# A change to a kernel

A Trainium2 kernel in raw Bass. Each change is traced through the code before it is run; then its result is given, and at the end why.

## The inputs

From the reference program:

~~~python
D_MODEL = 1024
BATCH = 1
SEQ = 512
DEPTH = 2
N_MIXERS = 2
N_A_LAYERS = (DEPTH + 1) // 2
N_B_LAYERS = DEPTH // 2
HG_EXPAND = 128
HG_HEADS = D_MODEL // HG_EXPAND
HG_KDIM = HG_EXPAND
HG_VDIM = D_MODEL // HG_HEADS
HG_CHUNK = 32
ATT_HEAD_DIM = 128
ATT_HEADS = D_MODEL // ATT_HEAD_DIM
DILATED_GROUPS = ((128, 1), (512, 4), (2048, 16))
N_GROUPS = len(DILATED_GROUPS)
ATT_QKV_COLS = N_GROUPS * 3 * ATT_HEADS * ATT_HEAD_DIM
ROPE_THETA = 500000.0
ROPE_DIM = ATT_HEAD_DIM // 4
D_FF = -(-(8 * D_MODEL) // (3 * 256)) * 256
NORM_EPS = 1e-6
ATT_HEADS_2 = 8
ATT_KV_HEADS = 2
ATT_HEAD_DIM_2 = 64
ATT_GROUP = ATT_HEADS_2 // ATT_KV_HEADS
WINDOW = 128
ATT_BLOCK = 128
ROPE_DIM_2 = ATT_HEAD_DIM_2 // 4
M_HEADS = 4
M_QK_DIM = 64
M_V_DIM = 128
M_CHUNK = 64
D_FF_2 = 4 * D_MODEL
EPS = 1e-6
ATT_Q_W = ATT_HEADS_2 * ATT_HEAD_DIM_2
ATT_KV_W = ATT_KV_HEADS * ATT_HEAD_DIM_2
M_QK_W = M_HEADS * M_QK_DIM
M_V_W = M_HEADS * M_V_DIM
D_IN = sum(IN_WIDTHS)
def setup_inputs(seed=0):
    out = dict(first_inputs(seed))
    for name, value in second_inputs(seed + 1).items():
        if name != "x":
            out[name + "_2"] = value
    return out
def setup_inputs(seed=0):
    import zlib
    import numpy as np
    out = dict(_drawn_inputs(seed))
    spreads = {}
    factors = {'norm_mix_2': 6.487,
     'att_q_norm_2': 8.0,
     'att_k_norm_2': 8.0,
     'att_sinks_2': 34.363,
     'm_head_norm_2': 8.0,
     'norm_ffn_2': 3.713}
    for name, (base, spread) in spreads.items():
        noise = np.random.default_rng([zlib.crc32(name.encode()), seed]).standard_normal(out[name].shape)
        drawn = base * np.exp(spread * noise) if base else spread * noise
        out[name] = jnp.asarray(drawn.astype(out[name].dtype))
    for name, factor in factors.items():
        out[name] = (out[name] * factor).astype(out[name].dtype)
    return out
~~~

## The kernel

This version passes the check below. Parts that the changes do not touch are left out, as marked.

~~~python
import concourse.bass as bass
import numpy as np
from concourse import mybir
from contextlib import ExitStack
F32 = mybir.dt.float32
F32R = mybir.dt.float32r
BF16 = mybir.dt.bfloat16
U16 = mybir.dt.uint16
I32 = mybir.dt.int32
ACT = mybir.ActivationFunctionType
ALU = mybir.AluOpType
AX = mybir.AxisListType.X
P = 128
S = 512
D = 1024
KT = D // P
TB = S // P
# ... lines 18 to 20 left out
ATT_HEADS, GROUPS = 8, 3
# ... lines 22 to 25 left out
SW_HEADS, SW_DIM = 8, 64
M_HEADS, M_CHUNK, M_DK = 4, 64, 64
FF2 = 4096
Z = {"q_a": 0, "k_a": 512, "v_a": 640, "q_m": 768, "k_m": 1024, "v_m": 1280, "o_m": 1792, "if": 2304, "gate": 2312}
ADA_BLOCKS = 12
ADA_FIRST = 4
SLOTS = 3
def constants():
# ... lines 34 to 50 left out
    first = {k: np.asarray(v, np.float32) for k, v in f.items()}
# ... lines 52 to 106 left out
    def give(self, ins, sem, n=1):
# ... lines 108 to 114 left out
    plan, order = {}, []
# ... lines 116 to 118 left out
        plan[name] = dict(blocks=blocks, chunks=chunks, ktiles=ktiles, evictor=evictor)
# ... lines 120 to 143 left out
        g.update(c0=c, t0=t, inner0=inner, mine=freed[g["evictor"]], other=freed["dve" if g["evictor"] == "act" else "act"])
# ... lines 145 to 149 left out
def build(nc, a, out, where1, where2, where3, stop=None):
    plan, order, n_chunks = gemm_plan()
# ... lines 152 to 157 left out
    def sem(name):
        return ctx.enter_context(nc.semaphore(name))
    with ctx:
# ... lines 161 to 175 left out
        rstd, gbias = last_columns[:, 0:3 * TB].rearrange("p (a j) -> p a j", a=3), last_columns[0:M_HEADS, 12:16]
# ... lines 177 to 191 left out
        with ExitStack() as room:
            at_v = sb("at_v", [P, TB, GROUPS * D], F32, room)
            at_qk = sb("at_qk", [P, 2, 2 * GROUPS, S], F32, room)
        with ExitStack() as room:
            gate = sb("gate", [P, 16, S], F32, room)
            with ExitStack() as sub:
                z_km, z_vm = sb("z_km", [P, TB, 256], F32, sub), sb("z_vm", [P, TB, M_HEADS, P + 1], F32, sub)
                z_om, z_if = sb("z_om", [P, 4, S], F32, sub), sb("z_if", [M_HEADS, 2, S], F32, sub)
                srow = sb("srow", [M_HEADS, 8, 8], F32, sub)
                with ExitStack() as sub2:
                    z_q = sb("z_q", [P, 4, S], F32, sub2)
                    z_v = sb("z_v", [P, TB, P], F32, sub2)
                    sel_r, max_hi, max_lo = (sb(n, [M_HEADS, 512], F32R, sub2) for n in ("sel_r", "max_row_hi", "max_row_lo"))
                with ExitStack() as sub2:
                    m_state = sb("m_state", [P, 7, P + 1], F32, sub2)
                    sb("up_to_64_bytes", [M_HEADS, 8], F32, sub2)
                    decay_hi, decay_lo = (sb(n, [M_HEADS, 512], F32R, sub2) for n in ("decay_row_hi", "decay_row_lo"))
# ... lines 209 to 219 left out
        row = [cosT[0:M_HEADS, :], masks[0:M_HEADS, 2 * S:4 * S].bitcast(F32), sinT[0:M_HEADS, :],
               masks[0:M_HEADS, 0:2 * S].bitcast(F32)]
        mcol, sinks_neg = mod[:, 0:80], mod[:, 80:96]
        z_qm = yT[:, 6:8, :]
        G = ctx.enter_context(nc.psum_tensor("G", [P, 4, 512], F32))
        X = ctx.enter_context(nc.psum_tensor("X", [P, 4, 512], F32))
        s_raw = [sem(f"raw_landed{i}") for i in range(SLOTS)]
# ... lines 227 to 231 left out
        s_ada_first = [[sem(f"first_ada_landed{p}_{i}") for i in range(2)] for p in range(ADA_FIRST)]
# ... lines 233 to 250 left out
        ms = {k: sem("mlstm_" + k) for k in ("softplus", "rows", "rows_exp", "rows_upper", "rows_split", "columns", "columns_copied", "k_transposed", "k_copied", "exponents", "weights_exp",
# ... lines 252 to 264 left out
        flat = lambda t: t.rearrange("p a s -> p (a s)")
        x_view = flat(yT[:, :, :]).rearrange("p (b n) -> p b n", b=TB)
        Xf = flat(X[:, :, :])
        u_full = flat(n_tokens[:, :, :]).rearrange("p (k s) -> p k s", k=KT)
        out_view = X[:, 2:4, :].rearrange("p b (i c) -> p (b i) c", c=256)
        banks, banksf = (X, G), (Xf, flat(G[:, :, :]))
        LBC, HNG, MHN = 104, 112, 120
        NMIX, NFFN, QN, KN = 64, 80, 96, 98
# ... lines 273 to 278 stand in the diff
        def att_mask(i):
            lo = sum(sum(att_width(j)) + 32 * (j + 1) for j in range(i))
            return lo, lo + att_width(i)[0] + 64 * (i + 1)
        def att_start(t):
            return 18 + 12 * (t // TB) + 3 * (t % TB)
        def att_at(T, after):
            return [t for t in range(ATT_TILES) if att_start(t) + after == T]
# ... lines 286 to 309 left out
        def heads_at(T, after):
            return [h for h in range(M_HEADS) if head_start(h) + after == T]
# ... lines 312 to 320 left out
        ON_PE = {1: 2, 2: 2}
        first_raw = [t.rearrange("p (s k n) -> p s k n", s=2, k=4) for t in (flat(hg_q[:, :, :]), flat(hg_f[:, :, :]), flat(hg_v[:, :, :]), flat(hg_g[:, :, :]))]
# ... lines 323 to 335 left out
        def ada_index(name, b):
            first = {"ffn_in00": ADA_FIRST + 7, "ffn_out00": ADA_FIRST + 13, "ffn_in01": ADA_FIRST + 15}
            return first[name] + b if name in first and (name, b) != ("ffn_in00", 0) else None
        TAILS = {"hg_out": "ffn_in00", "ffn_out01": "at_v", "at_out": "ffn_in10", "ffn_out11": "z0",
                 "mo0": "ff_in00", "ff_out01": "z1", "mo1": "ff_in10"}
        HEADS = set(TAILS.values())
        half = [slice(0, 256), slice(256, 512)]
        def half_tile(hf, m):
            return G[:, 2 * hf + m // 2, (m % 2) * 256:(m % 2) * 256 + 256]
        def half_pair(hf, i):
            return G[:, 2 * hf + i, :].rearrange("p (m c) -> p m c", m=2)
        def fold(t):
            return t.rearrange("p (h c) -> p h c", h=2)
        def summed_tile(name, b, m):
            if name in HEADS and b == 0 and name != "at_v":
                return G[:, m // 2::2, (m % 2) * 256:(m % 2) * 256 + 256]
            return fold(G[:, m, :])
        def residual(name):
            return {"hg_out": 0, "ffn_out01": 16, "at_out": 32, "ffn_out11": 48}.get(name)
        def affine(name, k):
# ... lines 356 to 358 left out
            c0 = {"ffn_out11": NMIX, "mo0": NFFN, "ff_out01": NMIX + 8, "mo1": NFFN + 8}[name]
            return cols_b[:, c0 + k:c0 + k + 1], None
        def blocks(name):
            return range(plan[name]["blocks"])
        def slot_of(name, b, s):
            g = plan[name]
            return (g["c0"] + b * g["chunks"] + s) % SLOTS
# ... lines 366 to 374 stand in the diff
            if s < g["chunks"] - 1:
                eng.wait_ge(s_inner, g["inner0"] + b * (g["chunks"] - 1) + s + 1)
            else:
                eng.wait_ge(s_tile, g["t0"] + 4 * b + 4)
        def source(name, s, b, k0, k1):
            rows = lambda w: w.rearrange("(t p) n -> p t n", p=P)[:, k0:k1, :]
            one = lambda w, n=512, off=0: [(0, rows(w)[:, :, bass.ds(b * 512 + off, n)])]
            if name == "hg":
                kind, hf = HG[b]
                return [(0, rows(a["hgrn_w_in"][0])[:, :, bass.ds(D * "qfvg".index(kind) + 512 * hf, 512)])]
            if name == "hg_out":
                return one(a["hgrn_w_out"][0])
            if name == "at_out":
                return one(a["attn_w_out"][0])
            if name == "at_v":
                return [(0, rows(a["attn_w_in"][0])[:, :, (b // 2) * 3 * D + 2 * D + (b % 2) * 512:][:, :, 0:512])]
            if name.startswith("at_qk"):
                w, p = rows(a["attn_w_in"][0]).rearrange("p t (g i h n) -> p t g i h n", g=GROUPS, i=3, h=ATT_HEADS), int(name[-1])
                return [(P * m, w[:, :, (4 * b + m) // 2 % 3, m % 2, 2 * p + (4 * b + m) // 6, :]) for m in range(4)]
            if name.startswith("ffn_in"):
                l, base = int(name[-2]), int(name[-1]) * FF1_TILES[0] * P
                w = rows(a["ffn_w_in"][l])
                return [(256 * i, w[:, :, bass.ds(b * 256 + (i * FF1 + base), 256)]) for i in range(2)]
            if name.startswith("ffn_out"):
                return one(a["ffn_w_out"][int(name[-2])])
# ... lines 400 to 406 stand in the diff
            if name.startswith("mo"):
                return one(a["w_out_2"][int(name[-1])])
            if name.startswith("ff_in"):
                return one(a["w_ff1_2"][int(name[-2])], off=int(name[-1]) * 2048)
            return one(a["w_ff2_2"][int(name[-2])])
        def first_row_tile(name):
            if name.startswith("ffn_out"):
                return int(name[-1]) * FF1_TILES[0]
            return int(name[-1]) * 16 if name.startswith("ff_out") else 0
        block = ctx.enter_context(nc.Block())
        @block.sync
        def _(sp):
            def chunk(name, s, b):
# ... lines 420 to 426 stand in the diff
                    for i in range(2):
                        (_, src), = source(name, s, b, k0 + i * nk // 2, k0 + (i + 1) * nk // 2)
                        sp.dma_start(raw[slot][:, i * nk // 2:(i + 1) * nk // 2, 0:src.shape[-1]],
                                     src).then_inc(s_raw[slot], 16)
            sp.dma_start(con1[:, :], a["con1"]).then_inc(s_con1, 16)
            sp.dma_start(x_view, a["x"][0].rearrange("(b p) n -> p b n", p=P)).then_inc(s_x, 16)
            w = a["ada_w"][0].rearrange("(s k p) n -> s p k n", p=P, k=4)
            for p, b in enumerate(FIRST_ADA):
                for i in range(2):
                    sp.dma_start(first_raw[p][:, i, :, :], w[i][:, :, 512 * b:512 * b + 512]).then_inc(s_ada_first[p][i], 16)
                if p == 1:
                    chunk(order[0], 0, 0)
            chunk(order[0], 1, 0)
            chunk(order[0], 0, 1)
            sp.dma_start(mask32[:, :], a["con2"][:, where2["mask32"][0]:where2["mask32"][1]]).then_inc(s_in, 16)
            sp.dma_start(sinks[:, :], a["att_sinks_2"].rearrange("l h -> (l h)").partition_broadcast(P)).then_inc(s_in, 16)
            with nc.allow_non_contiguous_dma(reason="sixteen gate biases"):
                for l in range(2):
                    for i in range(2):
                        sp.dma_start(gbias[:, 2 * l + i:2 * l + i + 1],
                                     a["m_gate_bias_2"][l:l + 1, 4 * i:4 * i + 4].rearrange("o h -> h o")).then_inc(s_in, 16)
            for name in order:
                g = plan[name]
                if name == "at_v":
# ... lines 451 to 453 left out
                    sp.dma_start(flat(selk[:, :, :]), a["con2"][:, where2["selk"][0]:where2["selk"][1]]).then_inc(s_con, 16)
                    sp.dma_start(sinT[:, :].bitcast(I32), a["positions"][0].partition_broadcast(P)).then_inc(s_con, 16)
                if name in ("z0", "z1"):
                    if name == "z0":
                        sp.wait_ge(s_rope1, 1)
                    else:
                        sp.wait_ge(ms["decay"], M_HEADS)
                    sp.dma_start(cosT[:, :], a["con2"][:, where2["cos2"][0]:where2["cos2"][1]]).then_inc(s_con2, 16)
                    sp.dma_start(sinT[:, :], a["con2"][:, where2["sin2"][0]:where2["sin2"][1]]).then_inc(s_con2, 16)
                for b in blocks(name):
                    for s in range(g["chunks"]):
                        c = g["c0"] + b * g["chunks"] + s
                        if c < SLOTS:
                            continue
                        wait_used(sp, c - SLOTS)
                        chunk(name, s, b)
# ... lines 470 to 475 left out
        def _(pool):
            for l in range(2):
                w = a["ada_w"][l].rearrange("(s k p) n -> s p k n", p=P, k=4)
                def load(b):
                    for s in range(2):
                        pool.wait_ge(s_astep, b * 8 + (8 * ADA_BLOCKS * l - 8 + 4 * (s + 1)))
                        pool.dma_start(ada_raw[:, s, :, :], w[s][:, :, bass.ds(b * 512, 512)]).then_inc(s_ada[s], 16)
# ... lines 483 to 489 left out
        def _(act):
            n = Counts(act)
            sc = nc.scalar
            def split(name, b, s):
                g = plan[name]
                c = g["c0"] + b * g["chunks"] + s + 2
                if c >= n_chunks:
                    return
                slot = c % SLOTS
                act.wait_ge(s_raw[slot], landed(c))
                nk, w = extent(c)
                sc.copy(w_hi[slot][:, 0:nk, 0:w], raw[slot][:, 0:nk, 0:w]).then_inc(s_hi, 1)
# ... lines 502 to 510 left out
            def evicted(g, b, m, *instructions):
                act.wait_ge(s_tile, b * 4 + (g["t0"] + m + 1))
                for f in instructions[:-1]:
                    f()
                instructions[-1]().then_inc(s_free["act"], 1)
            def nothing(g, b):
                pass
            def pair_summed(g, hf, i):
                if hf == 0:
                    act.wait_ge(s_part, parts[0] + 2 * i + 2)
                else:
                    act.wait_ge(s_tile, g["t0"] + 4 + 2 * i + 2)
            parts = [0]
            def norm_tail(name):
                g = plan[name]
                s0 = g["chunks"] - 2
                c0, summed = residual(name), name.startswith("ffn_out")
# ... lines 528 to 672 left out
            rows = [(rows_b[0:64, :], a["norm_g"].rearrange("l q (c p) -> (l q c) p", p=P)),
# ... lines 674 to 690 left out
            def first_w(s):
                act.wait_ge(s_raw[s], 32)
                sc.copy(w_hi[s][:, :, :], raw[s][:, :, :]).then_inc(s_hi, 1)
# ... lines 694 to 697 left out
            for k in range(4, KT):
                n.take(st["normed_transposed"])
                sc.copy(tmp[:, k, :], G[:, k - 4, :]).then_inc(s_free["act"], 1)
# ... lines 701 to 775 left out
            def attention(T):
# ... lines 777 to 792 left out
                for t in att_at(T, 7):
                    if t % TB == TB - 1:
                        h = t // TB
                        act.wait_ge(at["output_transposed"], h + 1)
                        sc.copy(yT[:, h, :].rearrange("p (i a r) -> p i a r", i=TB, r=4), X[:, 3, :].rearrange("p (i r a) -> p i a r", i=TB, r=4)).then_inc(at["done"], 1)
# ... lines 798 to 821 left out
            def window_keys(T, l):
# ... lines 823 to 835 left out
                elif T == 24:
                    n.take(ws["k_spread"])
                    n.take(ws["q_scaled"])
                    n.give(sc.copy(tmp[:, 0:2, :], X[:, 0:2, :]), ws["k_ready"])
            def window(T, l):
                for u in win_at(T, 4):
                    n.take(ws["transposed"])
                    w = 2 * P * len(keys_of(u % 4))
                    n.give(sc.copy(win_pt[u % 2][:, 0:w], X[:, 2, 0:w]), ws["copied"])
                for u in win_at(T, 1):
                    c = 12 * (u % 2)
                    n.take(ws["maximum"])
                    for a_ in range(2):
                        sc.activation(win_p[u % 2][:, 256 * a_:256 * a_ + 256], X[:, a_, 0:256], ACT.Exp,
                                      bias=stat[:, c + 2 + a_:c + 3 + a_], scale=SW_DIM ** -0.5, accum_out=stat[:, c + 4 + a_:c + 5 + a_])
                    n.give(sc.activation(stat[:, c + 6:c + 8], stat[:, c + 6:c + 8], ACT.Exp), ws["weights"])
                for u in win_at(T, 6):
                    if u % 4 == 3:
                        n.take(ws["output"])
                        n.give(sc.copy(yT[:, u // 4, :], X[:, 3, :]), ws["done"])
            def m_gates(T):
                if T == 41:
                    act.wait_ge(s_free["act"], z_freed[0])
                    n.give(sc.activation(row[0], z_if[:, 1, :], ACT.Abs), s_act)
# ... lines 860 to 862 left out
                    n.give(sc.activation(row[0], row[0], ACT.Ln, bias=1.0), ms["softplus"])
                elif T == 51:
                    n.take(ms["rows"])
# ... lines 866 to 869 left out
                elif T == 53:
                    sc.copy(sel_r[:, :], sel4[0:M_HEADS, :])
                    n.give(sc.copy(max_hi[:, :], row[2]), ms["rows_upper"])
                elif T == 58:
                    n.own(ms["rows_exp"])
                    n.give(sc.copy(decay_hi[:, :], row[0]), ms["rows_upper"])
            z_freed = [0]
            def gate_sigmoids(T, l):
                if T == 64:
                    act.wait_ge(s_free["act"], plan[f"zg{l}"]["mine"] + 8)
                    n.give(sc.activation(z_om[:, :, :], z_om[:, :, :], ACT.Sigmoid), s_gate)
# ... lines 881 to 887 left out
            def mlstm(T):
                for pr in range(2):
                    if T == 61 + pr:
                        n.take(ms["k_transposed"])
                        n.give(sc.copy(tmp[:, (4, 6)[pr], :], X[:, 1 + pr, :]), ms["k_copied"])
                for h in heads_at(T, 1):
                    n.take(ms["exponents"])
                    for j in range(TB):
                        ins = sc.activation(tmp[:, (0, 5)[h % 2], blk(j)], X[:, 0, blk(j)], ACT.Exp, bias=mcol[:, 4 * j + h:4 * j + h + 1])
# ... lines 897 to 904 left out
            def z_ticks(l):
                z_freed[0] = plan[f"z{l}"]["mine"] + 20
                for T in range(8, Z_TICKS):
# ... lines 908 to 912 left out
                    if T == BR_TICK - 3:
                        act.wait_ge(s_inner, plan[f"zg{l}"]["inner0"] + plan[f"zg{l}"]["blocks"])
                        act.wait_ge(ws["done"], n.given[ws["done"]])
                        for k in range(4):
                            n.give(sc.copy(u_hi[:, k, :], yT[:, k, :]), s_uhi)
                    m_split(T)
                    ended = z_ended(T)
                    if ended is not None and ended[0] != "br":
# ... lines 921 to 928 left out
            def m_split(T):
                for k in M_SPLIT.get(T, ()):
                    n.take(ms["done"])
                    n.give(sc.copy(u_hi[:, k, :], yT[:, k, :]), s_uhi)
            def z_evict(l, kind, b, m):
                g = plan[f"{kind}{l}"]
                if kind == "zg":
                    evicted(g, b, m, lambda: sc.copy(gate[:, b * 4 + m, :], G[:, m, :]))
# ... lines 937 to 957 stand in the diff
                    hg_ticks()
                elif name in TAILS:
                    norm_tail(name)
                elif name.startswith("ffn_in"):
                    def gates(g, b):
                        for m in range(2):
                            act.wait_ge(s_tile, b * 4 + (g["t0"] + m + 1))
                            act.wait_ge(s_free["dve"], b * 4 + (g["mine"] - 1 + m))
                            sc.activation(fold(silu_g[:, m, :]), summed_tile(name, b, m), ACT.Silu).then_inc(s_silu, 1)
                        for m in range(2):
                            act.wait_ge(s_free["dve"], b * 4 + (g["mine"] + 3 + m))
                            sc.copy(hid_hi[:, b * 2 + m, :], hid_f[:, m, :]).then_inc(s_fhi, 1)
                    linear(name, gates)
                elif name.startswith("ffn_out"):
                    linear(name, nothing)
                elif name == "at_v":
                    linear(name, lambda g, b: [evicted(g, b, m, lambda: sc.copy(at_v[:, m, b * 512:b * 512 + 512], G[:, m, :])) for m in range(4)])
# ... lines 975 to 978 left out
                    n.give(sc.activation(cosT[:, :], tmp[:, 3, :], ACT.Sin, scale=-1.0, bias=float(np.pi / 2)), a2d)
                elif name.startswith("at_qk"):
# ... lines 981 to 985 left out
                elif name.startswith("z"):
                    n.take(d2a)
                    linear(name, lambda g, b: [evicted(g, b, m, lambda: sc.copy(fold(z_q[:, m, :]), summed_tile(name, b, m))) for m in range(4)], bs=range(1))
                    z_ticks(int(name[-1]))
                elif name.startswith("br"):
                    def mixed_hi(g, b):
                        for k in range(4 * (b - 2), 4 * (b - 1)) if b >= 2 else ():
                            n.take(d2a)
                            n.give(sc.copy(mx_hi[:, k, :], gate[:, k, :]), s_uhi)
                    linear(name, mixed_hi, bs=range(2, 4))
                elif name.startswith("ff_in"):
                    gff = n.at(s_ff)
                    def relu2(g, b):
                        def hi(m):
                            act.wait_ge(s_ff, b * 4 + (gff + 2 + m + 1))
                            sc.copy(ff_hi[:, b * 4 + m, :], sq_f[:, m % 2, :]).then_inc(s_fhi, 1)
                        for m in range(4):
                            act.wait_ge(s_ff, b * 4 + (gff + m + 1))
                            evicted(g, b, m, lambda: sc.activation(fold(relu_f[:, m % 2, :]), summed_tile(name, b, m), ACT.Relu))
# ... lines 1005 to 1011 left out
            for k in range(KT):
                act.wait_ge(s_back, k + 1)
                sc.copy(x_view[:, :, blk(k)], X[:, :, blk(k % 4)]).then_inc(s_res, 1)
        @block.vector
        def _(dve):
# ... lines 1017 to 1022 left out
            def split(name, b, s):
                g = plan[name]
                c = g["c0"] + b * g["chunks"] + s + 2
                if c >= n_chunks:
                    return
                slot = c % SLOTS
# ... lines 1029 to 1031 left out
            def linear(name, evict, after=None, bs=None):
                g = plan[name]
                for b in bs or blocks(name):
# ... lines 1035 to 1037 left out
                    if ada is not None:
                        ada_products(ada)
                    evict(g, b)
                    if ada is not None:
                        ada_add(ada)
                    split(name, b, g["chunks"] - 1)
                    if after is not None:
                        after(b)
            def evicted(g, b, m, f):
                dve.wait_ge(s_tile, b * 4 + (g["t0"] + m + 1))
                f().then_inc(s_free["dve"], 1)
            def nothing(g, b):
                pass
            def ada_products(i, parts=range(2)):
                acc = accs[:, i % 2, :]
                for s in parts:
# ... lines 1054 to 1062 left out
            def ada_add(i):
                dve.wait_ge(s_asum, i + 1)
                tt(mod[:, bass.ds(i * 4, 4)], X[:, 3, 0:4], cols_a[:, bass.ds(i * 4, 4)], ALU.add).then_inc(s_mod, 1)
            def first_products(p, ks):
                first = ON_PE.get(p, 0)
                for k in ks:
# ... lines 1069 to 1076 left out
                    ins.then_inc(s_astep, 1 + first if k == first else 1)
# ... lines 1078 to 1097 left out
            parts = [0]
            def boundary(name):
                g = plan[name]
                s0 = g["chunks"] - 2
                c0, summed = residual(name), name.startswith("ffn_out")
# ... lines 1103 to 1141 left out
                def y_summed(hf, i):
                    k = slice(4 + 2 * i, 6 + 2 * i)
                    if hf == 0:
                        dve.wait_ge(s_part, parts[0] + 2 * i + 2)
# ... lines 1146 to 1152 left out
                def added_sum(hf, i):
                    k = slice(4 + 2 * i, 6 + 2 * i)
                    if hf == 0:
                        dve.wait_ge(s_part, parts[0] + 2 * i + 2)
# ... lines 1157 to 1266 left out
            def mixing(l, q):
                m0, c0, g0 = 48 * l + 24 * q, 32 * l + 16 * q, 32 * l + 16 * q
# ... lines 1269 to 1425 left out
            def rotation(p, b, j, part):
# ... lines 1427 to 1430 left out
                if part == 0:
                    dve.wait_ge(s_free["act"], plan[f"at_qk{p}"]["mine"] + 4 * b + 2 * j + 2)
# ... lines 1433 to 1633 left out
            for name in order:
# ... lines 1635 to 1646 left out
                elif name.startswith("ffn_in"):
                    l, hf = int(name[-2]), int(name[-1])
                    fr, fhi, silu = n.at("fr"), n.at("fhi"), n.at("silu")
                    def product(g, b):
# ... lines 1651 to 1653 left out
                        for m in range(2):
                            dve.wait_ge(s_fr, b * 2 + (fr + 2))
                            evicted(g, b, 2 + m, lambda: tt(fold(hid_f[:, m, :]), fold(silu_g[:, m, :]), summed_tile(name, b, 2 + m), ALU.mult))
# ... lines 1657 to 1668 left out
                elif name.startswith("at_qk"):
# ... lines 1670 to 1674 left out
                elif name.startswith("z"):
                    n.give(v.memset(z_vm[:, :, :, P:P + 1], 1.0), d2a)
# ... lines 1677 to 1710 left out
        def _(pe):
            n = Counts(pe)
            mm, tr = nc.tensor.matmul, nc.tensor.transpose
            def linear(name, x_hi, x_lo, tiles=None, x0=lambda b: 0, after=None, tick=None):
                g = plan[name]
                for b in blocks(name):
# ... lines 1717 to 1722 left out
                    elif name.startswith("br") and b == 2:
                        last_k_apart(name, b, x_hi, x_lo, x0, tick)
                    else:
                        plain(name, b, x_hi, x_lo, tiles, x0, range(1 if name == "at_out" and b == 0 else 0, g["chunks"]), tick=tick)
                    ada = ada_index(name, b)
                    if ada is not None:
                        ada_sum(ada)
                    if after is not None:
                        after(b)
            OUT_TICKS = (97, 101, 104, 107)
            def plain(name, b, x_hi, x_lo, tiles, x0, chunks, ms=range(4), tick=None):
                g = plan[name]
                for s in chunks:
                    slot = slot_of(name, b, s)
                    pe.wait_ge(s_lo, b * g["chunks"] + (g["c0"] + s + 1))
                    nk = min(4, g["ktiles"] - 4 * s)
                    w, xs = (w_hi[slot], w_lo[slot]), (x_hi, x_lo)
                    for m in ms:
                        if tick is not None:
# ... lines 1742 to 1747 left out
                        spec = tiles(b, m) if tiles else None
                        last_k = g["ktiles"] - 1
                        for part in (spec if isinstance(spec, list) else [None]):
                            for k in range(nk):
                                kk = 4 * s + k
                                if m == 0 and name in operand and part in (None, (spec or [0])[0]):
                                    split_done, base = operand[name]
                                    pe.wait_ge(split_done, base + x0(b) + kk + 1)
# ... lines 1756 to 1763 stand in the diff
                                        tok, (c0, c1_), (o0, o1) = part
                                        ins = mm(G[:, m, o0:o1], tokens(xs[ix][:, kk, :], tok), w[iw][:, k, c0:c1_],
                                                 start=first, stop=last, skip_group_check=True)
                        if s == g["chunks"] - 1:
                            ins.then_inc(s_tile, 1)
                        elif m == 3:
                            ins.then_inc(s_inner, 1)
            def last_k_apart(name, b, x_hi, x_lo, x0, tick):
                g, slot = plan[name], slot_of(name, b, 0)
                w, xs = (w_hi[slot], w_lo[slot]), (x_hi, x_lo)
                split_done, base = operand[name]
                pe.wait_ge(s_lo, b + (g["c0"] + 1))
                def step(m, k):
                    if m == 0:
                        pe.wait_ge(split_done, base + x0(b) + k + 1)
                    for iw, ix in PASSES:
                        ins = mm(G[:, m, :], w[iw][:, k, blk(m)], xs[ix][:, x0(b) + k, :], start=(k, iw, ix) == (0, 0, 0), stop=(k, iw, ix) == (3, 1, 0),
                                 skip_group_check=True)
# ... lines 1782 to 1791 left out
            def half_step(name, hf, s, m, k, b, x_hi, x_lo):
                g, slot, kk = plan[name], slot_of(name, b, s), 4 * s + k
                w, xs = (w_hi[slot], w_lo[slot]), (x_hi, x_lo)
                for iw, ix in PASSES:
                    ins = mm(half_tile(hf, m), w[iw][:, k, m * P:m * P + P], xs[ix][:, kk, half[hf]],
                             start=m % 2 == 0 and kk == 0 and (iw, ix) == (0, 0), stop=kk == g["ktiles"] - 1 and (iw, ix) == (1, 0),
                             skip_group_check=True)
                return ins
            def tail(name, x_hi, x_lo):
                g = plan[name]
                s0 = g["chunks"] - 2
                kind = "s" if residual(name) is None else "f" if name.startswith("ffn_out") else "d"
                bank = 2 if kind == "s" else 0
                for s, hf in [(s, hf) for s in range(s0) for hf in range(2)]:
                    pe.wait_ge(s_lo, g["c0"] + g["chunks"] + s + 1)
# ... lines 1807 to 1813 left out
                for hf in range(2):
                    for s in (s0, s0 + 1):
                        if hf == 0:
                            pe.wait_ge(s_lo, g["c0"] + g["chunks"] + s + 1)
                        for m in range(4):
                            if s == 0 and m % 2 == 0:
                                pe.wait_ge(s_free["dve"], g["mine"] + 2 * hf + m // 2 + 1)
                            for k in range(min(4, g["ktiles"] - 4 * s)):
# ... lines 1822 to 1843 left out
            def column_sums(bank, sq, js, start):
                for j in js:
                    ins = mm(X[:, bank, j:j + 1], sq[:, blk(j)], ones[:, 0:1], start=start and j == 0, stop=True, skip_group_check=True)
# ... lines 1847 to 1877 left out
            def head(name, x_hi, x_lo, tiles):
# ... lines 1879 to 1883 left out
                for hf in range(2):
# ... lines 1885 to 1887 left out
                    for s in range(2):
                        if hf == 0:
                            pe.wait_ge(s_lo, g["c0"] + s + 1)
                        slot = slot_of(name, 0, s)
                        w, xs = (w_hi[slot], w_lo[slot]), (x_hi, x_lo)
                        for k in range(4):
                            kk = 4 * s + k
                            pe.wait_ge(s_u, base + 8 * hf + kk + 1)
# ... lines 1896 to 1939 left out
            def transposes(out_bank, src, count, sem_, dst0=0):
                for j in range(count):
                    ins = tr(out_bank[:, blk(dst0 + j)], src(j), ident)
                if sem_ is not None:
# ... lines 1944 to 1957 left out
            def first_block(x_hi, x_lo):
                def step(s, m, k):
                    w, xs = (w_hi[s], w_lo[s]), (x_hi, x_lo)
# ... lines 1961 to 2054 left out
            def attention(T):
# ... lines 2056 to 2063 left out
                for t in att_at(T, 0):
# ... lines 2065 to 2074 left out
                    for g in range(GROUPS):
                        c0, c1_ = (w0 + w1 * (g - 1), w0 + w1 * g) if g else (0, w0)
# ... lines 2077 to 2131 left out
            def window(T):
                for u in win_at(T, 5):
# ... lines 2134 to 2138 left out
                    for j, kb in enumerate(keys):
                        for a_ in range(2):
                            ins = mm(X[64 * a_:64 * a_ + 64, 3, blk(i)], z_v[:, kb, 64 * kv:64 * kv + 64], win_pt[u % 2][:, blk(a_ * len(keys) + j)],
                                     start=i == 0, stop=kb == i, skip_group_check=True, tile_position=(0, 64 * a_))
                    if i == 3:
                        n.give(ins, ws["output"])
                for u in win_at(T, 0):
# ... lines 2146 to 2152 left out
                    for a_ in range(2):
                        mm(X[:, a_, 0:256], identb, mk("sw", 256 if i else 0, 512 if i else 256), start=True, stop=False, skip_group_check=True)
                    for a_ in range(2):
                        r = slice(64 * a_, 64 * a_ + 64)
                        ins = mm(X[:, a_, 0 if i else P:256], z_q[r, t, blk(i)], tmp[r, kv, lo:(i + 1) * P],
                                 start=False, stop=True, skip_group_check=True)
                    n.give(ins, ws["scores"])
                for u in win_at(T, 3):
                    cur = (0, 1) if u % 4 else (1,)
                    n.take(ws["normalized"])
                    for j, c in enumerate([2 * a_ + k for a_ in range(2) for k in cur]):
                        ins = tr(X[:, 2, blk(j)], win_p[u % 2][:, blk(c)], ident)
                    n.give(ins, ws["transposed"])
            def gate_columns(T):
                if T != 59:
                    return
                gi = z_if[:, 0, :]
                n.take(ms["rows_exp"])
                n.take(ws["weights"])
                for j in range(TB):
                    mm(X[:, 0, 4 * j:4 * j + 4], gi[:, blk(j)], ident[0:4, 0:4], start=j == 0, stop=True, skip_group_check=True)
                    mm(X[:, 0, 16 + 4 * j:20 + 4 * j], row[1][:, blk(j)], ident[0:4, 0:4], start=False, stop=True, skip_group_check=True)
                    mm(X[:, 0, 64 + 4 * j:68 + 4 * j], row[3][:, blk(j)], ident[0:4, 0:4], start=False, stop=True, skip_group_check=True)
                for h in range(M_HEADS):
                    ins = mm(X[:, 0, 32 + 8 * h:40 + 8 * h], sel4[0:4, blk(h)], srow[:, 6, :], start=False, stop=True, skip_group_check=True)
                n.give(ins, ms["columns"])
            def mlstm(T):
# ... lines 2180 to 2185 left out
                for h in heads_at(T, 4):
# ... lines 2187 to 2189 left out
                    for j in range(TB):
                        mm(out_view[:, j, 0:P + 1], W[:, blk(j)], z_vm[:, j, h, :], start=j % 2 == 0, stop=False, skip_group_check=True)
                    for c in range(1, 8):
                        r = slice(64 * (c % 2), 64 * (c % 2) + 64)
                        ins = mm(out_view[r, c // 2, 0:P + 1], qs[:, 64 * c:64 * c + 64], m_state[:, c - 1, :],
                                 start=False, stop=c == 7, skip_group_check=True)
                    n.give(ins, ms["output"])
                for h in heads_at(T, 0):
# ... lines 2198 to 2201 left out
                    mm(X[:, 0, :], identb, mk("ml", 0, 512), start=True, stop=False)
                    if h == 0:
                        n.take(ms["rows_split"])
                    mm(X[:, 0, :], sel, max_hi[:, :], start=False, stop=False)
                    n.give(mm(X[:, 0, :], sel, max_lo[:, :], start=False, stop=True), ms["exponents"])
                    n.take(ms["q_alone"])
                    for j in range(TB):
                        ins = mm(X[:, 1, blk(j)], tmp[:, (4, 6)[pr], blk(j)], tmp[:, 1, blk(j)], start=True, stop=True, skip_group_check=True)
                    n.give(ins, ms["scores"])
                for h in heads_at(T, 1):
# ... lines 2212 to 2214 left out
                    mm(X[:, 0, :], sel_r[:, blk(h)], decay_hi[:, :], start=True, stop=False)
                    n.give(mm(X[:, 0, :], sel_r[:, blk(h)], decay_lo[:, :], start=False, stop=True), ms["decay"])
                for h in heads_at(T, 2):
# ... lines 2218 to 2222 left out
                    for c in range(7):
                        r = slice(64 * (c % 2), 64 * (c % 2) + 64)
                        bank, i = m_bank(c)
                        ins = mm(X[:, bank, (P + 1) * i:(P + 1) * (i + 1)], tmp[r, 3, blk(c // 2)], z_vm[r, c // 2, h, :],
                                 start=True, stop=True, skip_group_check=True)
# ... lines 2228 to 2234 left out
            def u_ready():
                operand[name] = (s_u, n.at(s_u))
                n.skip(s_u, KT * (2 if name in HEADS else 1))
            n.skip(s_fr, 2)
            fr = [0]
            def token_tiles(b, m):
                return [(m, (0, 512), (0, 512))]
# ... lines 2242 to 2256 stand in the diff
                    pe.wait_ge(s_res, k)
                for j in range(TB):
                    ins = tr(X[:, j, blk(k % 4)], hT[:, k, blk(j)], ident)
                ins.then_inc(s_back, 1)
            def result_tick(t):
                k = {24: 0, 25: 1, 26: 2, 27: 3, 30: 4, 31: 5}.get(t)
                if k is not None:
                    result_tile(k)
            for name in order:
# ... lines 2266 to 2273 left out
                elif name.startswith("ffn_in"):
# ... lines 2275 to 2285 left out
                elif name.startswith("at_qk"):
# ... lines 2287 to 2297 left out
                elif name.startswith("br"):
                    u_ready()
                    linear(name, u_hi, u_lo, x0=lambda b: 0 if b < 2 else 4, tick=lambda t: z_steps(BR_TICK + t) if t <= 8 else None)
# ... lines 2301 to 2315 left out
NAMES = ["x", "c", "positions", "ada_w", "ada_b", "norm_g", "hgrn_w_in", "hgrn_lower_bounds", "hgrn_norm_g",
         "hgrn_w_out", "attn_w_in", "attn_w_out", "ffn_w_in", "ffn_w_out", "norm_mix_2", "w_in_2", "att_q_norm_2",
         "att_k_norm_2", "att_sinks_2", "m_gate_bias_2", "m_head_norm_2", "w_att_branch_2", "w_m_branch_2",
         "w_out_2", "norm_ffn_2", "w_ff1_2", "w_ff2_2"]
def make(nc, inputs, stop=None):
    first, second, m = constants()
    con1, where1 = pack(first)
# ... lines 2323 to 2339 left out
~~~

## The check

Each version is built for the chip and then run in the instruction-level simulator with its race detector on. The run must end, and the outputs must be finite and agree with the reference within bounds. A version can fail by a data race, a semaphore race, a deadlock, NaN or inf, wrong values, a read of memory that it has not written, or a refusal by the build. The simulator fills memory that was never written with NaN and refuses most reads of bytes that still belong to an earlier tile.

## Change 1, to the kernel above

~~~diff
--- before.py
+++ after.py
@@ -273,6 +273,9 @@
         A1, C1, A2, C2 = 0, 8, 16, 24
         blk = lambda j: slice(j * P, (j + 1) * P)
         PASSES = ((0, 0), (0, 1), (1, 0))
+        z_run = lambda *parts: [(sum(n for _, n in parts[:i]), first, n) for i, (first, n) in enumerate(parts)]
+        Z_COLUMNS = (z_run((Z["q_a"], 512)), z_run((Z["k_a"], P), (Z["o_m"], P), (Z["q_m"], 256)), z_run((Z["k_m"], 512)),
+                     z_run((Z["v_m"] + 256, 256), (Z["v_a"], P)), z_run((Z["o_m"] + P, 3 * P + 2 * M_HEADS)))
         ATT_TILES, ATT_TICKS = ATT_HEADS * TB, 24
         def att_width(i):
             return (256 if i else P), 32 * (i + 1)
@@ -366,9 +369,14 @@
         where_chunk = [(name, b, s) for name in order for b in range(plan[name]["blocks"]) for s in range(plan[name]["chunks"])]
         def extent(c):
             name, b, s = where_chunk[c]
-            return min(4, plan[name]["ktiles"] - 4 * s), 264 if name in ("z0", "z1") and b == 4 else 512
+            return min(4, plan[name]["ktiles"] - 4 * s), sum(n for _, _, n in Z_COLUMNS[b]) if name in ("z0", "z1") else 512
         def landed(c):
-            return sum(64 if where_chunk[e][0].startswith("at_qk") else 32 for e in range(c % SLOTS, c + 1, SLOTS))
+            return sum(16 * transfers(where_chunk[e]) for e in range(c % SLOTS, c + 1, SLOTS))
+        def transfers(chunk):
+            name, b, s = chunk
+            if name in ("z0", "z1"):
+                return max(2, len(Z_COLUMNS[b]))
+            return 4 if name.startswith("at_qk") else 2
         def wait_used(eng, c):
             name, b, s = where_chunk[c]
             g = plan[name]
@@ -400,7 +408,8 @@
             if name.startswith("zg"):
                 return one(a["w_in_2"][int(name[-1])], off=Z["gate"])
             if name.startswith("z"):
-                return one(a["w_in_2"][int(name[-1])], n=512 if b < 4 else 264)
+                w = rows(a["w_in_2"][int(name[-1])])
+                return [(at_, w[:, :, first:first + n]) for at_, first, n in Z_COLUMNS[b]]
             if name.startswith("br"):
                 w = a["w_att_branch_2" if b < 2 else "w_m_branch_2"][int(name[-1])]
                 return [(0, rows(w)[:, :, (b % 2) * 512:(b % 2) * 512 + 512])]
@@ -420,7 +429,7 @@
                 g = plan[name]
                 nk, k0 = min(4, g["ktiles"] - 4 * s), first_row_tile(name) + 4 * s
                 slot = slot_of(name, b, s)
-                if name.startswith(("at_qk", "ffn_in")):
+                if name.startswith(("at_qk", "ffn_in")) or name in ("z0", "z1") and len(Z_COLUMNS[b]) > 1:
                     for col, src in source(name, s, b, k0, k0 + nk):
                         sp.dma_start(raw[slot][:, 0:nk, col:col + src.shape[-1]], src).then_inc(s_raw[slot], 16)
                 else:
@@ -937,21 +946,20 @@
                 elif b == 1 and m == 0:
                     evicted(g, b, 0, lambda: sc.copy(z_k[:, 0, :], G[:, 0, :]))
                 elif b == 1 and m == 1:
-                    evicted(g, b, 1, lambda: sc.copy(flat(z_v[:, :, :]), G[:, 1, :]))
+                    evicted(g, b, 1, lambda: sc.copy(z_om[:, 0, :], G[:, 1, :]))
                 elif b == 1:
                     evicted(g, b, m, lambda: sc.copy(z_qm[:, m - 2, :], G[:, m, :]))
                 elif b == 2:
                     evicted(g, b, m, lambda: sc.copy(z_km[:, m, :], G[:, m, 0:256]),
                             lambda: sc.copy(z_vm[:, m, 0:2, 0:P], G[:, m, 256:512].rearrange("p (h d) -> p h d", h=2)))
-                elif b == 3 and m < 2:
-                    evicted(g, b, m, *[lambda j=j: sc.copy(z_vm[:, 2 * m + j, 2:4, 0:P], G[:, m, 256 * j:256 * j + 256].rearrange("p (h d) -> p h d", h=2))
-                                       for j in range(2)])
                 elif b == 3:
-                    evicted(g, b, m, lambda: sc.copy(z_om[:, m - 2, :], G[:, m, :]))
-                elif m < 2:
-                    evicted(g, b, m, lambda: sc.copy(z_om[:, 2 + m, :], G[:, m, :]))
+                    evicted(g, b, m, lambda: sc.copy(z_vm[:, m, 2:4, 0:P], G[:, m, 0:256].rearrange("p (h d) -> p h d", h=2)),
+                            lambda: sc.copy(z_v[:, m, :], G[:, m, 256:256 + P]))
+                elif m < 3:
+                    evicted(g, b, m, lambda: sc.copy(z_om[:, 1 + m, :], G[:, m, :]))
                 else:
-                    evicted(g, b, m, lambda: sc.activation(z_if[:, m - 2, :], G[0:4, m, :], ACT.Identity, bias=gbias[:, 2 * l + m - 2:2 * l + m - 1]))
+                    evicted(g, b, m, *[lambda i=i: sc.activation(z_if[:, i, :], G[32 * i:32 * i + 4, m, :], ACT.Identity, bias=gbias[:, 2 * l + i:2 * l + i + 1])
+                                       for i in range(2)])
             for name in order:
                 l = int(name[-2]) if name.startswith(("ffn", "ff_")) else 0
                 if name == "hg":
@@ -1756,8 +1764,11 @@
                                 for iw, ix in PASSES:
                                     first = kk == 0 and (iw, ix) == (0, 0) and (part is None or part is spec[0])
                                     last = kk == last_k and (iw, ix) == (1, 0)
-                                    if part is None:
-                                        c0, c1_ = spec or (m * P, m * P + P)
+                                    if spec == "gates":
+                                        ins = mm(G[0:64, m, :], gate_rows(w[iw], k), xs[ix][:, x0(b) + kk, :], start=first, stop=last,
+                                                 skip_group_check=True)
+                                    elif part is None:
+                                        c0, c1_ = m * P, m * P + P
                                         ins = mm(G[0:c1_ - c0, m, :], w[iw][:, k, c0:c1_], xs[ix][:, x0(b) + kk, :],
                                                  start=first, stop=last, skip_group_check=True)
                                     else:
@@ -2242,15 +2253,15 @@
             def value_tiles(b, m):
                 return [(m if b < 2 else slice(m, S, 4), (0, 512), (0, 512))]
             def z_tiles(b, m):
-                if b == 1 and m == 1:
-                    return [(j, (P, 2 * P), (j * P, (j + 1) * P)) for j in range(TB)]
                 if b == 2:
                     return [(m, (0, 512), (0, 512))]
-                if b == 3 and m < 2:
-                    return [(2 * m + j, (0, 256), (256 * j, 256 * j + 256)) for j in range(2)]
-                if b == 4 and m >= 2:
-                    return (256 + 4 * (m - 2), 260 + 4 * (m - 2))
-                return None
+                if b == 3:
+                    return [(m, (0, 3 * P), (0, 3 * P))]
+                return "gates" if (b, m) == (4, 3) else None
+            def gate_rows(w, k):
+                x = w[:, k, 3 * P:3 * P + 64].rearrange("p (a c) -> p a c", a=2)
+                print(x, x.tensor, x.offset, x.ap); print(bass.AP.__doc__)
+                return bass.AP(x.tensor, x.offset, [x.ap[0], [M_HEADS, 2], x.ap[2]])
             def result_tile(k):
                 pe.wait_ge(s_free["dve"], plan[order[-1]]["mine"] + k + 1)
                 if k:
~~~

### Trace

1. Hunks in order.
 - `z_run`/`Z_COLUMNS`: five column layouts for the z blocks.
 - `extent`, `landed`, `transfers`: z widths and the `s_raw` counts.
 - `source`: z returns a list of (column, slice).
 - `chunk`: z blocks with several runs take the list branch.
 - `z_evict`: new targets for `z_om`, `z_v`, `z_vm` and `z_if`, all from G.
 - `plain`: a `"gates"` spec writing `G[0:64, m, :]`.
 - `z_tiles` and `gate_rows`: new specs, a hand-built access pattern and two host prints.

2. Layout by numbers. With q_a 0, k_a 512, v_a 640, q_m 768, k_m 1024, v_m 1280, o_m 1792, if 2304:
 - Block 0 is 0..511 at column 0.
 - Block 1 is 512..639 at 0, 1792..1919 at 128, and 768..1023 at 256.
 - Block 2 is 1024..1535. This holds k_m (256) and the first 256 of v_m.
 - Block 3 is 1536..1791 at 0 and 640..767 at 256, 384 wide.
 - Block 4 is 1920..2311, 392 wide: three output-gate tiles and eight gate columns.

 Every column from 0 to 2311 appears once. Widths 512, 512, 512, 384 and 392 are what `extent` gives.

3. Do DMA increments match `landed`? Block 1 has three runs, so three DMAs and 48. Block 3 has two runs, so 32. Blocks 0, 2 and 4 have one run, so `len(Z_COLUMNS[b]) > 1` is false and the halving branch issues two DMAs, 32, equal to `max(2, 1)`. There `(_, src), =` unpacks exactly one pair. at_qk keeps 64 and the rest 32, so `first_w`'s wait for 32 stands. Each wait is the total through its own chunk, and `wait_used(sp, c - SLOTS)` holds back the next load of that slot. The counts agree.

4. Block 1 eviction. m=0 gives columns 0..127 to `z_k`, m=1 gives 128..255 to `z_om[:, 0, :]`, and m=2,3 give q_m. `z_tiles` returns None for block 1, so `c0, c1_ = m * P, m * P + P` matches. `z_om[:, 0, :]` is now written two blocks earlier. Could its bytes still be in use? It sits in the same nest as `z_km` and `z_vm`. Layer 0's reader of it finishes before br0 ends, whose output feeds mo0 and the ff layers, and z1 depends on those through its operand. Other views over those bytes are declared in lines left out, so that part cannot be checked further.

5. Block 3. The spec is `[(m, (0, 3 * P), (0, 3 * P))]`: `tokens(..., m)` is stationary and 384 columns move into `G[:, m, 0:384]`, 1536 bytes, inside one 2 KiB bank. The group starts with `part is spec[0]`, true for the single part. Evicted are `G[:, m, 0:256]` into heads 2 and 3 of `z_vm`, and `G[:, m, 256:384]` into `z_v[:, m, :]`, 128 wide. One `s_free` increment per m remains, because `evicted` attaches it to the last instruction only.

6. Is `z_v` late for its reader? It was written whole in block 1; now token block m arrives in block 3. With two chunks of four m per block, if a tick is one m, block 3's last chunk is ticks 28 to 31. Window keys finish preparation at T=24, and the output matmul for unit u comes five ticks after its start, following the ACT copy at offset four that gives `ws["copied"]`. ACT queues are strict FIFO, as the Trainium skill's PSUM page states, so a copy issued after the eviction puts the eviction before the increment. `win_at` and PE lines 2134 to 2138 are left out, so the exact ticks stay unseen. No printed line shows the reader ahead of the writer.

7. Block 4, m=0..2: columns 0..383 go to `z_om[:, 1..3, :]`. Together with block 1 all four tiles are written before the sigmoid at T=64. At m=3 the spec is `"gates"`: `isinstance(spec, list)` is false, so part is None. The guard `(spec or [0])[0]` is evaluated only at m == 0, so the string is not indexed there. Removing the tuple spec loses its only printed producer, the old block 4 line.

8. `gate_rows`: x is [128, 2, 32] from column 384, and the second step is replaced by 4. Row r < 32 reads column 384+r; row 32+r reads 388+r. So partitions 0..3 hold gate columns 384..387, and 32..35 hold 388..391. The last column read is 388+31 = 419, below 512, in the same partition row, so nothing runs out of the tensor.

9. Columns 392..419 are not loaded for block 4. Were they ever written? For s=0 the slot was last used three chunks earlier by block 2, s=1, 512 wide. For s=1 it was block 3, s=0, 384 wide, and before that block 2, s=0, 512 wide. They therefore hold old finite weights in a live tensor, ordered before PE by the earlier split counts. Each stationary column affects only its own output partition, so junk reaches G partitions 8..31 and 36..63, which no eviction reads.

10. PSUM state. The first pass uses `start=first`. For M=64 it clears bank 3's bits over partitions 0..63 and later passes accumulate there. On s=1, `kk` is at least 4, so no second start occurs. The `s_tile` increment is on the last matmul of m=3.

11. Gate eviction reads `G[0:4]` and `G[32:36]`, each starting at a quadrant boundary, with biases `2*l+0` and `2*l+1` on partitions 0..3. The outputs are `z_if[:, 0]` and `z_if[:, 1]`, the same as before. Both precede the one increment, and `m_gates` waits for `mine + 20`. The Trainium skill does not bar a ScalarE input from starting in another quadrant than its output.

12. Is the hand-built operand legal? Dim 0 is kept as `x.ap[0]`, and later dims are element steps along the partition, which the skill's SBUF page requires; the overlap is in a read. The constructor is given tensor, offset and [step, count] pairs, the fields an access pattern contains. The two prints run on the host and emit nothing, but they show the call was being explored, and a constructor or shape refusal there cannot be excluded.

13. Weighing. Columns, transfer counts, eviction targets and PSUM groups all close. The riskiest new access is the overlapping stationary read, closed for memory by 419 < 512 and by the earlier 512-wide splits. Open are the builder's acceptance of that pattern and the unseen window tick. No fault follows from printed lines, so a pass is forecast narrowly, with a refusal by the build as the main alternative.

Verdict before the run: it passes the check (chance of passing: 52 in 100).

### Result

The version was refused by the build.

~~~text
AssertionError: matmul: the stationary operand (lhsT) lowers to [[2048, 128], [4, 2], [1, 32]], which must be a [K, M] pattern with exactly one free dimension (got 3 dims including the partition dim); slice or rearrange lhsT so its free dims merge (the compiler back end: "RHS AP can only have one free dimension")
  line 1718, in build: @block.tensor
  line 2308, in _: linear(name, u_hi, u_lo, z_tiles, tick=z_steps)
  line 1734, in linear: plain(name, b, x_hi, x_lo, tiles, x0, range(1 if name == "at_out" and b == 0 else 0, g["chunks"]), tick=tick)
  line 1768, in plain: ins = mm(G[0:64, m, :], gate_rows(w[iw], k), xs[ix][:, x0(b) + kk, :], start=first, stop=last,
~~~

## Trying a fix

The build refuses the stationary operand at line 1768: [[2048, 128], [4, 2], [1, 32]] has 128 partitions and two free dims, while one is allowed. `gate_rows` sets it off with `[M_HEADS, 2]`: row r reads column 384 + r, row 32 + r reads 388 + r. A step of 4 over runs of 32 cannot merge into one step. A repair must supply 64 columns at step 1 with the second gate's four columns 32 after the first's. The load can lay them out: 416 columns from 1920 put 2304..2307 at 384..387, and a run of 32 from 2308 starts at 416. Mending `Z_COLUMNS` keeps one matmul per pass and the shared eviction. The surplus columns, up to 2339, are gate weights, present since `gate` spans sixteen tiles from 2312. No other printed operand is built by hand; the prints go too.

~~~diff
--- before.py
+++ after.py
@@ -276,5 +276,5 @@
         z_run = lambda *parts: [(sum(n for _, n in parts[:i]), first, n) for i, (first, n) in enumerate(parts)]
         Z_COLUMNS = (z_run((Z["q_a"], 512)), z_run((Z["k_a"], P), (Z["o_m"], P), (Z["q_m"], 256)), z_run((Z["k_m"], 512)),
-                     z_run((Z["v_m"] + 256, 256), (Z["v_a"], P)), z_run((Z["o_m"] + P, 3 * P + 2 * M_HEADS)))
+                     z_run((Z["v_m"] + 256, 256), (Z["v_a"], P)), z_run((Z["o_m"] + P, 3 * P + 32), (Z["if"] + M_HEADS, 32)))
         ATT_TILES, ATT_TICKS = ATT_HEADS * TB, 24
         def att_width(i):
@@ -1765,9 +1765,6 @@
                                     first = kk == 0 and (iw, ix) == (0, 0) and (part is None or part is spec[0])
                                     last = kk == last_k and (iw, ix) == (1, 0)
-                                    if spec == "gates":
-                                        ins = mm(G[0:64, m, :], gate_rows(w[iw], k), xs[ix][:, x0(b) + kk, :], start=first, stop=last,
-                                                 skip_group_check=True)
-                                    elif part is None:
-                                        c0, c1_ = m * P, m * P + P
+                                    if part is None:
+                                        c0, c1_ = spec or (m * P, m * P + P)
                                         ins = mm(G[0:c1_ - c0, m, :], w[iw][:, k, c0:c1_], xs[ix][:, x0(b) + kk, :],
                                                  start=first, stop=last, skip_group_check=True)
@@ -2258,9 +2255,5 @@
                 if b == 3:
                     return [(m, (0, 3 * P), (0, 3 * P))]
-                return "gates" if (b, m) == (4, 3) else None
-            def gate_rows(w, k):
-                x = w[:, k, 3 * P:3 * P + 64].rearrange("p (a c) -> p a c", a=2)
-                print(x, x.tensor, x.offset, x.ap); print(bass.AP.__doc__)
-                return bass.AP(x.tensor, x.offset, [x.ap[0], [M_HEADS, 2], x.ap[2]])
+                return (3 * P, 3 * P + 64) if (b, m) == (4, 3) else None
             def result_tile(k):
                 pe.wait_ge(s_free["dve"], plan[order[-1]]["mine"] + k + 1)
~~~

The stationary slice becomes columns 384..447 at step 1, one free dim of 64, into `G[0:64, 3, :]`. Block 4 now has two runs, so `chunk` issues two DMAs and `transfers` still gives 2, or 32. `extent` gives 448, so every column read is loaded and split. New risks are the 128-byte DMA runs, and faults the build had hidden: the eviction from partition 32 into partition 0, and the unseen window tick for `z_v`. These keep the forecast moderate. Chance of passing: 72 in 100.

The patched version passed the check.

The run confirms that the build accepts the one-run operand and that the outputs agree, with both gate groups still in one matmul per pass; the patched version was not run on a chip. The patch cures the fault and gives up a lean load: 448 columns in block 4 against 392. "every column read is loaded and split" rests for `w_lo` on DVE split lines left out. The sentence "A repair must supply 64 columns at step 1" is too strong: two matmuls per pass, each on one run of columns, one into `G[0:4, 3, :]` and one into `G[32:36, 3, :]`, would also give every stationary operand one free dim. The layout is needed only to keep both gate groups in one matmul. No other printed place needs mending.

## Why change 1 failed

The rule comes from the builder, which also quotes the compiler back end: outside the DoubleRow modes, the free dims of a matmul's stationary operand must merge into one, so here the outer step, 4, would have had to equal the inner step times the inner count, 32. Before the change, the tuple spec sliced `w[iw][:, k, c0:c1_]`, which has one free dim whatever the bounds, and each gate group had a tile of its own.

On a chip. The build refuses this version, so no program exists and nothing reaches a chip.

The trace in hindsight. Step 12 went wrong. It asked "Is the hand-built operand legal?" and answered from the rule of the Trainium skill's SBUF page on the partition dim and the element steps. That settles where the bytes are read, not how many free dims a stationary operand may have. The step left a refusal open, and step 13 still forecast a pass.

The printed lines gave a warning: the stationary operands that can be seen whole, such as `w[iw][:, k, c0:c1_]`, have one free dim, and the one from `gate_rows` was the first with two that cannot merge.

Step 9 also miscounts. With two chunks per block, block 4's s=1 has index 9. Its slot was used by index 6 (block 3, s=0) and before that by index 3, which is block 1, s=1, not block 2, s=0. That chunk is 512 wide too, so the conclusion stands. In the patched version nothing rests on it, since the two runs load all 64 columns that the gate operand reads.

To carry over. When a change gives matmul a new stationary operand, whether sliced, rearranged or built by hand, check, outside the DoubleRow modes, that its free dims merge into one. Being inside the tensor with a correct partition dim is not enough for this builder.
